# A change to a kernel

A Trainium2 kernel in Tile. Each change is traced through the code before it is run; then its result is given, and at the end why.

## The inputs

From the reference program:

~~~python
D_MODEL = 2048
BATCH = 1
SEQ = 256
DEPTH = 1
CHUNK = 64
NORM_EPS = 1e-6
GDN_HEADS = 8
GDN_HEAD_DIM = 128
GDN_WIDTH = GDN_HEADS * GDN_HEAD_DIM
GDN_CONV = 4
ATT_HEADS = 8
ATT_HEAD_DIM = 128
ATT_WIDTH = ATT_HEADS * ATT_HEAD_DIM
ATT_LEFT_CHUNKS = 8
BAND = (ATT_LEFT_CHUNKS + 1) * CHUNK
REL_MAX = 256
REL_SIZE = REL_MAX + CHUNK
D_FF = 5504
IN_SPLIT = (GDN_WIDTH, GDN_WIDTH, GDN_WIDTH, GDN_WIDTH, GDN_HEADS, GDN_HEADS,
            ATT_WIDTH, ATT_WIDTH, ATT_WIDTH, D_MODEL, D_MODEL)
IN_WIDTH = sum(IN_SPLIT)
kernel_name = "hybrid_gdn_chunkattn_macaron_block"
_drawn_inputs = setup_inputs
def setup_inputs(seed: int = 0) -> dict:
    key = jax.random.key(seed)
    ks = jax.random.split(key, 24)
    f32 = jnp.float32
    L = DEPTH
    nrm = lambda k, shape, fan_in: jax.random.normal(k, shape, f32) * (fan_in ** -0.5)
    gain = lambda k, shape: 1.0 + 0.02 * jax.random.normal(k, shape, f32)
    dt = jnp.exp(jax.random.uniform(ks[8], (L, GDN_HEADS), f32, math.log(1e-3), math.log(1e-1)))
    return {
        "x": jax.random.normal(ks[0], (BATCH, SEQ, D_MODEL), f32),
        "ffn1_norm": gain(ks[1], (L, D_MODEL)),
        "ffn1_w_gate": nrm(ks[2], (L, D_MODEL, D_FF), D_MODEL),
        "ffn1_w_up": nrm(ks[3], (L, D_MODEL, D_FF), D_MODEL),
        "ffn1_w_down": nrm(ks[4], (L, D_FF, D_MODEL), D_FF),
        "mix_norm": gain(ks[5], (L, D_MODEL)),
        "w_in": nrm(ks[6], (L, D_MODEL, IN_WIDTH), D_MODEL),
        "gdn_conv": nrm(ks[7], (L, GDN_CONV, 3 * GDN_WIDTH), GDN_CONV),
        "gdn_A_log": jnp.log(jax.random.uniform(ks[9], (L, GDN_HEADS), f32, 1.0, 16.0)),
        "gdn_dt_bias": dt + jnp.log(-jnp.expm1(-dt)),
        "gdn_out_norm": gain(ks[10], (L, GDN_HEAD_DIM)),
        "att_q_norm": gain(ks[11], (L, ATT_HEAD_DIM)),
        "att_k_norm": gain(ks[12], (L, ATT_HEAD_DIM)),
        "att_rel_bias": 0.1 * jax.random.normal(ks[13], (L, ATT_HEADS, REL_SIZE), f32),
        "w_branch_gdn": nrm(ks[14], (L, GDN_WIDTH, D_MODEL), GDN_WIDTH),
        "w_branch_att": nrm(ks[15], (L, ATT_WIDTH, D_MODEL), ATT_WIDTH),
        "w_out": nrm(ks[16], (L, D_MODEL, D_MODEL), D_MODEL),
        "ffn2_norm": gain(ks[17], (L, D_MODEL)),
        "ffn2_w_gate": nrm(ks[18], (L, D_MODEL, D_FF), D_MODEL),
        "ffn2_w_up": nrm(ks[19], (L, D_MODEL, D_FF), D_MODEL),
        "ffn2_w_down": nrm(ks[20], (L, D_FF, D_MODEL), D_FF),
    }
def setup_inputs(seed=0):
    import zlib
    import numpy as np
    out = dict(_drawn_inputs(seed))
    spreads = {}
    factors = {'ffn1_norm': 5.903,
     'mix_norm': 5.132,
     'gdn_out_norm': 8.0,
     'att_q_norm': 8.0,
     'att_k_norm': 8.0,
     'att_rel_bias': 29.238,
     'ffn2_norm': 22.304}
    for name, (base, spread) in spreads.items():
        noise = np.random.default_rng([zlib.crc32(name.encode()), seed]).standard_normal(out[name].shape)
        drawn = base * np.exp(spread * noise) if base else spread * noise
        out[name] = __import__('jax').numpy.asarray(drawn.astype(out[name].dtype))
    for name, factor in factors.items():
        out[name] = (out[name] * factor).astype(out[name].dtype)
    return out
~~~

## The kernel

This version passes the check below.

~~~python
import math
from contextlib import ExitStack
from itertools import chain
import numpy as np
import concourse.bass as bass
import concourse.tile as tile
from concourse import mybir
from concourse._compat import with_exitstack
F32 = mybir.dt.float32
F32R = mybir.dt.float32r
AF = mybir.ActivationFunctionType
ALU = mybir.AluOpType
AX = mybir.AxisListType
P = 128
T = 256
D = 2048
KD = D // P
FF = 5504
KF = FF // P
H = 8
W = H * P
EPS = 1e-6
BIG = 1e30
NB = 18
B32 = 32
ZG = (352, 352, 336)
@with_exitstack
def block_kernel(ctx: ExitStack, tc: tile.TileContext, a: dict, out: bass.AP):
    nc = tc.nc
    PS = bass.MemoryType.PSUM
    cp = ctx.enter_context(tc.tile_pool(name="const", bufs=1))
    hp = ctx.enter_context(tc.tile_pool(name="heap", bufs=NB))
    wp = ctx.enter_context(tc.tile_pool(name="wts", bufs=3))
    tp = ctx.enter_context(tc.tile_pool(name="tmp", bufs=2))
    sp = ctx.enter_context(tc.tile_pool(name="small", bufs=1))
    accp = ctx.enter_context(tc.tile_pool(name="acc", bufs=4, space=PS))
    corep = ctx.enter_context(tc.tile_pool(name="core", bufs=4, space=PS))
    def heap(shape, dt, name):
        return hp.tile(shape, dt, tag="h", name=name)
    def acc_bank(name):
        return accp.tile([P, 512], F32, tag="acc", name=name)
    def core_bank(name):
        return corep.tile([P, 512], F32, tag="core", name=name)
    def f32(ap):
        return ap.bitcast(F32)
    x_blk = []
    for b in range(2):
        t = heap([P, 8, T], F32, f"x{b}")
        for q in range(2):
            nc.sync.dma_start(t[:, 4 * q : 4 * q + 4, :], a["x"][:, 8 * b + 4 * q : 8 * b + 4 * q + 4, :])
        x_blk.append(t)
    def x(k):
        return x_blk[k // 8][:, k % 8, :]
    vec = cp.tile([P, a["vec"].shape[1]], F32, name="vec")
    nc.scalar.dma_start(vec, a["vec"])
    cst = cp.tile([P, 6, P], F32, name="cst")
    nc.scalar.dma_start(cst, a["cst"])
    ident, upper, lower, m_lo, m_up, ones = (cst[:, i, :] for i in range(6))
    hd = cp.tile([P, 2, H], F32, name="hd")
    nc.scalar.dma_start(hd, a["hd"].partition_broadcast(P))
    vcol = lambda i: vec[:, i : i + 1]
    V_N = (0, KD, 2 * KD)
    V_CONV = 3 * KD
    V_QN, V_KN, V_ON = (V_CONV + 96 + i for i in range(3))
    def rsqrt(dst, v, n, nm):
        s = tp.tile([P, T], F32, name=f"rs_s{nm}", tag="su", bufs=4)[:, :n]
        r = tp.tile([P, T], F32, name=f"rs_r{nm}", tag="su", bufs=4)[:, :n]
        nc.scalar.activation(s, v, AF.Sqrt)
        nc.vector.reciprocal(r, s)
        nc.vector.tensor_mul(s, r, r)
        nc.vector.tensor_mul(s, s, v)
        nc.vector.tensor_scalar(s, s, -0.5, 1.5, op0=ALU.mult, op1=ALU.add)
        nc.vector.tensor_mul(dst, r, s)
    class Xr:
        def __init__(self, nm, wi):
            self.nm, self.wi = nm, wi
            self.blk = []
            self.acc = sp.tile([P, T], F32, name=f"ssq{nm}", tag="ssq", bufs=1)
        def add(self, k):
            if k % 4 == 0:
                self.blk.append(heap([P, 4, 2, T], F32R, f"xr{self.nm}_{k}"))
            b = self.blk[-1][:, k % 4]
            w = vcol(V_N[self.wi] + k)
            nc.scalar.activation(b[:, 0, :], x(k), AF.Copy, scale=w)
            nc.vector.scalar_tensor_tensor(
                b[:, 1, :], x(k), w, f32(b[:, 0, :]), op0=ALU.mult, op1=ALU.subtract
            )
        def square(self, k):
            if k == 0:
                nc.gpsimd.tensor_mul(self.acc, x(k), x(k))
            else:
                sq = tp.tile([P, T], F32, name=f"sq{self.nm}_{k}", tag="sq")
                nc.gpsimd.tensor_mul(sq, x(k), x(k))
                nc.gpsimd.tensor_add(self.acc, self.acc, sq)
        def finish(self):
            ps = core_bank(f"nps{self.nm}")
            nc.tensor.matmul(ps[:, 0:T], ones, self.acc, start=True, stop=True)
            v = tp.tile([P, T], F32, name=f"nv{self.nm}", tag="su", bufs=4)
            nc.vector.tensor_scalar(v, ps[:, 0:T], 1.0 / D, EPS, op0=ALU.mult, op1=ALU.add)
            self.rb = sp.tile([P, T], F32, name=f"rb{self.nm}", tag="rb", bufs=2)
            rsqrt(self.rb, v, T, f"n{self.nm}")
        def by_token(self):
            ps = core_bank(f"nbs{self.nm}")
            self.rn = sp.tile([P, 2], F32, name=f"rn{self.nm}", tag="rn")
            for t in range(2):
                nc.tensor.transpose(ps[:, t * P : (t + 1) * P], self.rb[:, t * P : (t + 1) * P], ident)
                nc.vector.tensor_copy(self.rn[:, t : t + 1], ps[:, t * P : t * P + 1])
        def mov(self, k):
            return self.blk[k // 4][:, k % 4]
    uid = [0]
    def load_split(src, n):
        uid[0] += 1
        raw = wp.tile([P, 1024], F32, tag="raw", name=f"raw{uid[0]}", bufs=4)
        nc.sync.dma_start(raw[:, :n], src)
        wh = wp.tile([P, 1024], F32R, tag="wh", name=f"wh{uid[0]}")
        wl = wp.tile([P, 1024], F32R, tag="wl", name=f"wl{uid[0]}")
        nc.scalar.copy(wh[:, :n], raw[:, :n])
        nc.vector.tensor_sub(wl[:, :n], raw[:, :n], f32(wh[:, :n]))
        return wh, wl
    def run(gen):
        for _ in gen:
            pass
    def weave(core, fill):
        for n in core:
            for _ in range(n):
                next(fill, None)
    def gemm_t(ps, src, kt, mov):
        run(gemm_steps(ps, src, kt, mov))
    def gemm_steps(ps, src, kt, mov):
        k = 0
        for o in range(0, kt * P, 1024):
            n = min(1024, kt * P - o)
            wh, wl = load_split(src[:, o : o + n], n)
            for j in range(n // P):
                mv = mov(k)
                nc.tensor.matmul(
                    ps, wh[:, j * P : (j + 1) * P], mv.rearrange("p a t -> p (a t)"),
                    start=(k == 0), stop=False, skip_group_check=True,
                )
                nc.tensor.matmul(
                    ps[:, 0:T], wl[:, j * P : (j + 1) * P], mv[:, 0, :],
                    start=False, stop=(k == kt - 1), skip_group_check=True,
                )
                k += 1
            if k < kt:
                yield
    def gemm_n(pss, src, kt, mov, n):
        run(gemm_n_steps(pss, src, kt, mov, n))
    def gemm_n_steps(pss, src, kt, mov, n):
        per = 1024 // n
        k = 0
        for o in range(0, kt, per):
            c = min(per, kt - o)
            wh, wl = load_split(src[:, o * n : (o + c) * n], c * n)
            for j in range(c):
                mv = mov(k)
                whj, wlj = (w[:, j * n : (j + 1) * n] for w in (wh, wl))
                for t in range(2):
                    hi = mv[:, 0, t * P : (t + 1) * P]
                    lo = mv[:, 1, t * P : (t + 1) * P]
                    st, en = k == 0, k == kt - 1
                    nc.tensor.matmul(pss[t][:, :n], hi, whj, start=st, stop=False)
                    nc.tensor.matmul(pss[t][:, :n], hi, wlj, start=False, stop=False)
                    nc.tensor.matmul(pss[t][:, :n], lo, whj, start=False, stop=en)
                k += 1
            if k < kt:
                yield
    def gather(ps, nm):
        lo = tp.tile([P, T], F32, name=f"lo{nm}", tag="lo", bufs=3)
        nc.scalar.copy(lo, ps[:, T:])
        s = tp.tile([P, T], F32, name=f"su{nm}", tag="su", bufs=4)
        nc.vector.tensor_add(s, ps[:, 0:T], lo)
        return s
    def split_to(hi, lo, src):
        nc.scalar.copy(hi, src)
        nc.vector.tensor_sub(lo, src, f32(hi))
    def ffn(nm, xr, wg, wu, wd, after):
        hid = []
        for c in range(KF):
            if c % 4 == 0:
                hid.append(heap([P, 4, 2, T], F32R, f"hid{nm}_{c}"))
            pg = acc_bank(f"pg{nm}_{c}")
            gemm_t(pg, wg[c], KD, xr.mov)
            pu = acc_bank(f"pu{nm}_{c}")
            gemm_t(pu, wu[c], KD, xr.mov)
            if c == 0:
                xr.finish()
            g = gather(pg, f"g{nm}_{c}")
            nc.vector.tensor_mul(g, g, xr.rb)
            nc.scalar.activation(g, g, AF.Silu)
            u = gather(pu, f"u{nm}_{c}")
            nc.vector.tensor_mul(u, u, xr.rb)
            nc.vector.tensor_mul(u, u, g)
            hb = hid[-1][:, c % 4]
            split_to(hb[:, 0, :], hb[:, 1, :], u)
        for d in range(KD):
            ps = acc_bank(f"pd{nm}_{d}")
            gemm_t(ps, wd[d], KF, lambda k: hid[k // 4][:, k % 4])
            lo = tp.tile([P, T], F32, name=f"dl{nm}_{d}", tag="lo", bufs=3)
            nc.scalar.activation(lo, ps[:, T:], AF.Copy, scale=0.5)
            nc.vector.scalar_tensor_tensor(x(d), ps[:, 0:T], 0.5, x(d), op0=ALU.mult, op1=ALU.add)
            nc.vector.tensor_add(x(d), x(d), lo)
            if after:
                after.add(d)
                after.square(d)
            else:
                nc.sync.dma_start(out[:, d, :], x(d))
    def attention_project(xr, ab):
        nat = {nm: heap([P, 2, H, P], F32, f"att_{nm}") for nm in "qkv"}
        flat = nat["v"].rearrange("p t h d -> p t (h d)")
        c0 = 0
        for g, n in enumerate(ZG):
            pss = [acc_bank(f"pav{g}{t}") for t in range(2)]
            gemm_n(pss, a["wv"][:, c0 * KD : (c0 + n) * KD], KD, xr.mov, n)
            m = min(n, W - c0)
            for t in range(2):
                sc = xr.rn[:, t : t + 1]
                nc.scalar.activation(flat[:, t, c0 : c0 + m], pss[t][:, :m], AF.Copy, scale=sc)
                if m < n:
                    nc.scalar.activation(
                        ab[:, :, t, :], pss[t][:, m:n].rearrange("p (i h) -> p i h", i=2), AF.Copy, scale=sc
                    )
            c0 += n
        for i, nm in enumerate("qk"):
            for g in range(2):
                pss = [acc_bank(f"pa{nm}{g}{t}") for t in range(2)]
                gemm_n(pss, a["wa"][2 * i + g], KD, xr.mov, 512)
                for t in range(2):
                    nc.scalar.activation(
                        nat[nm][:, t, 4 * g : 4 * g + 4, :], pss[t].rearrange("p (h d) -> p h d", h=4),
                        AF.Copy, scale=xr.rn[:, t : t + 1],
                    )
        return nat
    def attention(nat, ob):
        bias = heap([P, 2, H, P], F32, "att_bias")
        nc.sync.dma_start(bias, a["bias"])
        nc.vector.memset(bias[0:64, 0, :, 64:128], -BIG)
        ss = sp.tile([P, 2, 2, H], F32, name="att_ss")
        for i, nm in enumerate("qk"):
            sqb = heap([P, 2, H, P], F32, f"asq{nm}")
            for t in range(2):
                sq = sqb[:, t]
                nc.scalar.activation(sq, nat[nm][:, t], AF.Square)
                nc.vector.reduce_sum(ss[:, i, t, :], sq, axis=AX.X)
                yield 1
        v = sp.tile([P, 2, 2, H], F32, name="att_v")
        nc.vector.tensor_scalar(v, ss, 1.0 / P, EPS, op0=ALU.mult, op1=ALU.add)
        r = sp.tile([P, 2, 2, H], F32, name="att_r")
        flat = lambda t: t.rearrange("p i t h -> p (i t h)")
        rsqrt(flat(r), flat(v), 32, "att")
        nc.vector.tensor_scalar_mul(r[:, 0], r[:, 0], P**-0.5)
        qk = sp.tile([P, 1], F32, name="att_qk")
        nc.vector.tensor_mul(qk, vcol(V_QN), vcol(V_KN))
        tr = {}
        yield 1
        for i, nm in enumerate("qk"):
            for t in range(2):
                nc.vector.tensor_mul(
                    nat[nm][:, t], nat[nm][:, t], r[:, i, t, :].unsqueeze(2).to_broadcast([P, H, P])
                )
            tr[nm] = heap([P, H, T], F32, f"att_{nm}T")
            for t in range(2):
                for g in range(2):
                    ps = core_bank(f"atr{nm}{t}{g}")
                    for j in range(4):
                        nc.tensor.transpose(ps[:, j * P : (j + 1) * P], nat[nm][:, t, 4 * g + j, :], ident)
                    dst = tr[nm][:, 4 * g : 4 * g + 4, t * P : (t + 1) * P]
                    src = ps.rearrange("p (h d) -> p h d", h=4)
                    if nm == "q":
                        nc.vector.tensor_scalar_mul(dst, src, qk)
                    else:
                        nc.scalar.copy(dst, src)
                    yield 1
        qT, kT, vn = tr["q"], tr["k"], nat["v"]
        scr = heap([P, 4, 4 * P], F32, "att_scr")
        it = 0
        for t in range(2):
            nk = (t + 1) * P
            hn = 4 // (t + 1)
            for h0 in range(0, H, hn):
                tag = f"{t}_{h0}"
                ps = core_bank(f"as{tag}")
                psv = ps.rearrange("p (h k) -> p h k", h=hn)
                for j in range(hn):
                    nc.tensor.matmul(
                        psv[:, j, :], qT[:, h0 + j, t * P : (t + 1) * P], kT[:, h0 + j, 0:nk], start=True, stop=True
                    )
                s = scr[:, it % 2].rearrange("p (h k) -> p h k", h=hn)
                ptT = scr[:, 2 + it % 2].rearrange("p (h a k) -> p h a k", h=hn, k=P)
                it += 1
                if t == 0:
                    nc.vector.tensor_add(s, psv, bias[:, 0, h0 : h0 + hn, :])
                else:
                    for j in range(2):
                        nc.vector.tensor_add(
                            s[:, :, j * P : (j + 1) * P], psv[:, :, j * P : (j + 1) * P], bias[:, 1 - j, h0 : h0 + hn, :]
                        )
                mx = sp.tile([P, hn], F32, name=f"mx{tag}", tag="mx", bufs=3)
                nc.vector.tensor_reduce(mx, s, axis=AX.X, op=ALU.max, negate=True)
                den = sp.tile([P, hn], F32, name=f"den{tag}", tag="den", bufs=3)
                for j in range(hn):
                    nc.scalar.activation(
                        s[:, j, :], s[:, j, :], AF.Exp, bias=mx[:, j : j + 1], accum_out=den[:, j : j + 1]
                    )
                nc.vector.reciprocal(den, den)
                for j in range(hn):
                    nc.vector.tensor_scalar_mul(s[:, j, :], s[:, j, :], den[:, j : j + 1])
                yield 1
                pt = core_bank(f"apt{tag}")
                sv = s.rearrange("p h (a k) -> p (h a) k", k=P)
                for j in range(4):
                    nc.tensor.transpose(pt[:, j * P : (j + 1) * P], sv[:, j, :], ident)
                nc.scalar.copy(scr[:, 2 + (it - 1) % 2], pt)
                yield 1
                po = core_bank(f"ao{tag}")
                for j in range(hn):
                    for b in range(t + 1):
                        nc.tensor.matmul(
                            po[:, j * P : (j + 1) * P], vn[:, b, h0 + j, :], ptT[:, j, b, :],
                            start=(b == 0), stop=(b == t),
                        )
                dst = ob[h0 // 4][:, h0 % 4 : h0 % 4 + hn, :, t * P : (t + 1) * P]
                src = po[:, 0 : hn * P].rearrange("p (h k) -> p h k", h=hn)
                split_to(dst[:, :, 0, :], dst[:, :, 1, :], src)
    def gdn_project(xr, blk):
        for i, nm in enumerate("qkv"):
            blk[nm] = heap([P, H, T], F32, f"gdn_{nm}")
            for h in range(H):
                ct = 8 * i + h
                ps = acc_bank(f"pc{ct}")
                yield from gemm_steps(ps, a["wc"][ct], KD, xr.mov)
                s = gather(ps, f"c{ct}")
                nc.vector.tensor_mul(s, s, xr.rb)
                y = tp.tile([P, T], F32, name=f"cy{ct}", tag="sq")
                cw = lambda j: vcol(V_CONV + 4 * ct + j)
                nc.scalar.activation(y, s, AF.Copy, scale=cw(3))
                for j in range(1, 4):
                    nc.vector.scalar_tensor_tensor(
                        y[:, j:], s[:, : T - j], cw(3 - j), y[:, j:], op0=ALU.mult, op1=ALU.add
                    )
                nc.scalar.activation(blk[nm][:, h, :], y, AF.Silu)
                yield
    def gdn_core(blk, ab, res):
        QT, KT, VT = blk["q"], blk["k"], blk["v"]
        S16 = [P, 2, H]
        def small(nm):
            return sp.tile(S16, F32, name=f"gs_{nm}")
        u = small("u")
        for t in range(2):
            nc.vector.tensor_add(u[:, t], ab[:, 0, t], hd[:, 1])
        e, den, s1, s2, pl = (small(n) for n in ("e", "den", "s1", "s2", "pl"))
        nc.scalar.activation(e, u, AF.Abs)
        nc.scalar.activation(e, e, AF.Exp, scale=-1.0)
        nc.vector.tensor_scalar_add(den, e, 2.0)
        nc.vector.reciprocal(den, den)
        nc.vector.tensor_mul(s1, e, den)
        nc.vector.tensor_mul(s2, s1, s1)
        nc.vector.tensor_scalar(pl, s2, 2.0 / 17, 2.0 / 15, op0=ALU.mult, op1=ALU.add)
        for c in (13, 11, 9, 7, 5, 3, 1):
            nc.vector.tensor_mul(pl, pl, s2)
            nc.vector.tensor_scalar_add(pl, pl, 2.0 / c)
        nc.vector.tensor_mul(pl, pl, s1)
        nc.vector.tensor_scalar_max(u, u, 0.0)
        nc.vector.tensor_add(u, u, pl)
        al = sp.tile([P, H], F32, name="gs_al")
        nc.scalar.activation(al, hd[:, 0], AF.Exp)
        g = small("g")
        for t in range(2):
            nc.vector.scalar_tensor_tensor(g[:, t], u[:, t], -1.0, al, op0=ALU.mult, op1=ALU.mult)
        beta = small("beta")
        nc.scalar.activation(beta, ab[:, 1], AF.Exp, scale=-1.0)
        nc.vector.tensor_scalar_add(beta, beta, 1.0)
        nc.vector.reciprocal(beta, beta)
        pG = core_bank("pG")
        for t in range(2):
            nc.tensor.matmul(pG[:, t * H : (t + 1) * H], upper, g[:, t], start=True, stop=True)
        nc.tensor.matmul(pG[:, 2 * H : 3 * H], lower, g[:, 0], start=True, stop=True)
        G = small("G")
        nc.vector.tensor_copy(G.rearrange("p t h -> p (t h)"), pG[:, 0 : 2 * H])
        eL = sp.tile([P, H], F32, name="gs_eL")
        nc.scalar.activation(eL, pG[:, 2 * H : 3 * H], AF.Exp)
        eG = small("eG")
        nc.scalar.activation(eG, G, AF.Exp)
        yield 1
        ss = sp.tile([P, 2, 2, H], F32, name="gdn_ss")
        sqb = heap([P, 4, 4, P], F32, "gdn_sq")
        for i, src in enumerate((KT, QT)):
            for t in range(2):
                for hh in range(2):
                    ps = core_bank(f"psq{i}{t}{hh}")
                    for j in range(4):
                        nc.tensor.transpose(ps[:, j * P : (j + 1) * P], src[:, 4 * hh + j, t * P : (t + 1) * P], ident)
                    sq = sqb[:, 2 * t + hh]
                    nc.scalar.activation(sq, ps.rearrange("p (h d) -> p h d", h=4), AF.Square)
                    nc.vector.reduce_sum(ss[:, i, t, 4 * hh : 4 * hh + 4], sq, axis=AX.X)
                    yield (t + hh) % 2
        qe = small("qe")
        nc.vector.tensor_scalar(qe, ss[:, 1], EPS, P * EPS, op0=ALU.add, op1=ALU.mult)
        kv = small("kv")
        nc.vector.tensor_scalar_add(kv, ss[:, 0], EPS)
        rk = small("rk")
        rsqrt(rk.rearrange("p t h -> p (t h)"), kv.rearrange("p t h -> p (t h)"), 16, "gk")
        brk, nbr2, nbg = (small(n) for n in ("brk", "nbr2", "nbg"))
        nc.vector.tensor_mul(brk, beta, rk)
        nc.vector.scalar_tensor_tensor(nbr2, brk, -1.0, rk, op0=ALU.mult, op1=ALU.mult)
        nc.vector.tensor_mul(nbg, nbr2, eG)
        E1 = heap([P, 2, H, P], F32, "gdn_E1")
        E2 = heap([P, 2, H, P], F32, "gdn_E2")
        for t in range(2):
            for hh in range(2):
                pB = core_bank(f"pB{t}{hh}")
                for j in range(4):
                    h = 4 * hh + j
                    nc.tensor.matmul(
                        pB[:, j * P : (j + 1) * P], g[:, t, h : h + 1].to_broadcast([P, P]), upper, start=True, stop=True
                    )
                for j in range(4):
                    h = 4 * hh + j
                    sl = pB[:, j * P : (j + 1) * P]
                    gc = G[:, t, h : h + 1]
                    nc.vector.scalar_tensor_tensor(E1[:, t, h], sl, gc, m_lo, op0=ALU.subtract, op1=ALU.max)
                    nc.vector.scalar_tensor_tensor(E2[:, t, h], sl, gc, m_up, op0=ALU.subtract, op1=ALU.min)
                yield 1
        for t in range(2):
            nc.scalar.activation(E1[:, t], E1[:, t], AF.Exp, scale=-1.0)
            nc.scalar.activation(E2[:, t], E2[:, t], AF.Exp)
        tk = lambda B, h, t: B[:, h, t * P : (t + 1) * P]
        grp = lambda ps: ps.rearrange("p (h d) -> p h d", h=4)
        units = lambda B: B.rearrange("p t h d -> p (t h) d")
        X = heap([P, 2 * H, P], F32, "gdn_X")
        Tt = heap([P, 2 * H, P], F32, "gdn_T")
        lw = heap([P, 2, B32 * B32], F32, "gdn_lw")
        ls = heap([P, 4, 512], F32, "gdn_ls")
        Xl = ls[:, 0].rearrange("p (c i) -> p c i", i=B32)
        nc.sync.dma_start(Xl, a["xid"])
        nc.gpsimd.memset(X, 0.0)
        nc.gpsimd.memset(Tt, 0.0)
        strips = [slice(b, b + B32) for b in range(0, P, B32)]
        for t in range(2):
            for hh in range(2):
                ps = core_bank(f"pkk{t}{hh}")
                for j in range(4):
                    h = 4 * hh + j
                    nc.tensor.matmul(ps[:, j * P : (j + 1) * P], tk(KT, h, t), tk(KT, h, t), start=True, stop=True)
                for j in range(4):
                    h = 4 * hh + j
                    nc.vector.scalar_tensor_tensor(
                        E1[:, t, h], ps[:, j * P : (j + 1) * P], nbr2[:, t, h : h + 1], E1[:, t, h],
                        op0=ALU.mult, op1=ALU.mult,
                    )
                yield 1
        A = units(E1)
        Dp = lw[:, 0].rearrange("p (j a u) -> p j a u", a=2, u=2 * H)
        L = lw[:, 1].rearrange("p (j i) -> p j i", i=B32)
        for n, b in enumerate(strips):
            src = A[b, :, b].rearrange("p u j -> p j u").unsqueeze(2).to_broadcast([B32, B32, 2, 2 * H])
            if n % 2:
                nc.gpsimd.tensor_copy(Dp[b], src)
            else:
                nc.scalar.copy(Dp[b], src)
        nc.vector.transpose(lw[:, 1], lw[:, 0])
        for j in range(B32 - 1):
            n, m = B32 - 1 - j, min(j + 1, 16)
            p = ls[:, 1, : m * n].rearrange("p (c i) -> p c i", i=n)
            nc.vector.tensor_mul(
                p, L[:, j, j + 1 :].unsqueeze(1).to_broadcast([P, m, n]), Xl[:, :m, j : j + 1].to_broadcast([P, m, n])
            )
            nc.vector.tensor_add(Xl[:, :m, j + 1 :], Xl[:, :m, j + 1 :], p)
            if j % 5 == 4:
                yield 1
        yield 1
        nc.vector.transpose(ls[:, 1], ls[:, 0])
        for n, b in enumerate(strips):
            dst = X[b, :, b].rearrange("p u (a c) -> p u a c", a=2)
            src = ls[b, 1].rearrange("p (c a u) -> p u a c", a=2, u=2 * H)
            if n % 2:
                nc.gpsimd.tensor_copy(dst, src)
            else:
                nc.scalar.copy(dst, src)
        for b in strips:
            nc.vector.transpose(Tt[b, :, b], X[b, :, b])
        yield 1
        Q = ls[:, 2:4].rearrange("p a (u c) -> p (a u) c", c=64)
        def double(nm, right, take):
            for g in range(2):
                ps = core_bank(f"pq{nm}{g}")
                for j in range(8):
                    u = 8 * g + j
                    r = right(Tt[:, u])
                    dst = ps[:, 64 * j : 64 * j + 64]
                    nc.tensor.matmul(
                        dst.rearrange("p (a c) -> p a c", a=2) if len(r.shape) == 3 else dst, A[:, u], r, start=True, stop=True
                    )
                nc.scalar.copy(Q[:, 8 * g : 8 * g + 8], ps.rearrange("p (u c) -> p u c", c=64))
                yield 1
            for g in range(2):
                ps = core_bank(f"pt{nm}{g}")
                for j in range(8):
                    u = 8 * g + j
                    nc.tensor.matmul(ps[:, 64 * j : 64 * j + 64], X[:, u], Q[:, u], start=True, stop=True)
                take(slice(8 * g, 8 * g + 8), ps.rearrange("p (u c) -> p u c", c=64))
                yield 1
        def take32(us, v):
            nc.scalar.copy(Tt[0:32, us, 32:64], v[0:32, :, 0:32])
            nc.vector.tensor_copy(Tt[64:96, us, 96:128], v[64:96, :, 32:64])
        def take64(us, v):
            nc.vector.tensor_copy(Tt[0:64, us, 64:128], v[0:64])
        yield from double(32, lambda t: t.rearrange("p (a b c) -> p a b c", a=2, b=2)[:, :, 1, :], take32)
        for g in range(4):
            ps = core_bank(f"px{g}")
            for j in range(4):
                nc.tensor.transpose(ps[:, j * P : (j + 1) * P], Tt[:, 4 * g + j], ident)
            nc.scalar.copy(X[0:64, 4 * g : 4 * g + 4, 0:64], grp(ps)[0:64, :, 0:64])
            yield g % 2
        yield from double(64, lambda t: t[:, 64:128], take64)
        for t in range(2):
            for hh in range(2):
                hs = slice(4 * hh, 4 * hh + 4)
                ps = core_bank(f"pqk{t}{hh}")
                for j in range(4):
                    h = 4 * hh + j
                    nc.tensor.matmul(ps[:, j * P : (j + 1) * P], tk(KT, h, t), tk(QT, h, t), start=True, stop=True)
                nc.vector.tensor_mul(E2[:, t, hs], grp(ps), E2[:, t, hs])
                pv = core_bank(f"pvt{t}{hh}")
                for j in range(4):
                    nc.tensor.transpose(pv[:, j * P : (j + 1) * P], tk(VT, 4 * hh + j, t), ident)
                for j in range(4):
                    h = 4 * hh + j
                    nc.scalar.activation(tk(VT, h, t), pv[:, j * P : (j + 1) * P], AF.Copy, scale=brk[:, t, h : h + 1])
                if t == 0:
                    pk = core_bank(f"pkt{hh}")
                    for j in range(4):
                        nc.tensor.transpose(pk[:, j * P : (j + 1) * P], tk(KT, 4 * hh + j, t), ident)
                    for j in range(4):
                        h = 4 * hh + j
                        nc.scalar.activation(tk(KT, h, 0), pk[:, j * P : (j + 1) * P], AF.Copy, scale=eL[:, h : h + 1])
                yield 1
        S = QT[:, :, 0:P]
        kd = KT[:, :, 0:P]
        o = E2
        for t in range(2):
            for hh in range(2):
                hs = slice(4 * hh, 4 * hh + 4)
                if t == 1:
                    p1 = core_bank(f"pks{hh}")
                    for j in range(4):
                        h = 4 * hh + j
                        nc.tensor.matmul(p1[:, j * P : (j + 1) * P], tk(KT, h, 1), S[:, h], start=True, stop=True)
                    for j in range(4):
                        h = 4 * hh + j
                        nc.vector.scalar_tensor_tensor(
                            tk(VT, h, 1), p1[:, j * P : (j + 1) * P], nbg[:, 1, h : h + 1], tk(VT, h, 1),
                            op0=ALU.mult, op1=ALU.add,
                        )
                    yield 1
                p2 = core_bank(f"py{t}{hh}")
                for j in range(4):
                    h = 4 * hh + j
                    nc.tensor.matmul(p2[:, j * P : (j + 1) * P], Tt[:, H * t + h], tk(VT, h, t), start=True, stop=True)
                nc.scalar.copy(VT[:, hs, t * P : (t + 1) * P], grp(p2))
                yield 1
                if t == 0:
                    p3 = core_bank(f"psS{hh}")
                    for j in range(4):
                        h = 4 * hh + j
                        nc.tensor.matmul(p3[:, j * P : (j + 1) * P], kd[:, h], tk(VT, h, 0), start=True, stop=True)
                    nc.scalar.copy(S[:, hs], grp(p3))
                p4 = core_bank(f"po{t}{hh}")
                for j in range(4):
                    h = 4 * hh + j
                    nc.tensor.matmul(p4[:, j * P : (j + 1) * P], E2[:, t, h], tk(VT, h, t), start=True, stop=True)
                if t == 0:
                    nc.vector.tensor_copy(o[:, 0, hs], grp(p4))
                else:
                    p5 = core_bank(f"pqs{hh}")
                    for j in range(4):
                        h = 4 * hh + j
                        nc.tensor.matmul(p5[:, j * P : (j + 1) * P], tk(QT, h, 1), S[:, h], start=True, stop=True)
                    for j in range(4):
                        h = 4 * hh + j
                        nc.scalar.activation(
                            o[:, 1, h], p5[:, j * P : (j + 1) * P], AF.Copy, scale=eG[:, 1, h : h + 1]
                        )
                    nc.vector.tensor_add(o[:, 1, hs], grp(p4), o[:, 1, hs])
                yield 1
        so = small("so")
        sqb = heap([P, 2, H, P], F32, "gdn_osq")
        for t in range(2):
            sq = sqb[:, t]
            nc.scalar.activation(sq, o[:, t], AF.Square)
            nc.vector.reduce_sum(so[:, t], sq, axis=AX.X)
        nc.vector.scalar_tensor_tensor(so, so, 1.0 / P, qe, op0=ALU.mult, op1=ALU.add)
        ro = small("ro")
        rsqrt(ro.rearrange("p t h -> p (t h)"), so.rearrange("p t h -> p (t h)"), 16, "go")
        res[:] = o, ro
    def z_project(xr, res):
        z = heap([P, 2, H, P], F32, "gdn_z")
        res.append(z)
        for g in range(2):
            pss = [acc_bank(f"pz{g}{t}") for t in range(2)]
            yield from gemm_n_steps(pss, a["wa"][4 + g], KD, xr.mov, 512)
            for t in range(2):
                nc.scalar.activation(
                    z[:, t, 4 * g : 4 * g + 4, :], pss[t].rearrange("p (h d) -> p h d", h=4),
                    AF.Silu, scale=xr.rn[:, t : t + 1],
                )
            yield
    def gdn_out(o, ro, z, oa):
        for t in range(2):
            for hh in range(2):
                for j in range(4):
                    h = 4 * hh + j
                    nc.vector.scalar_tensor_tensor(
                        o[:, t, h], o[:, t, h], ro[:, t, h : h + 1], z[:, t, h], op0=ALU.mult, op1=ALU.mult
                    )
                ps = core_bank(f"pot{t}{hh}")
                for j in range(4):
                    nc.tensor.transpose(ps[:, j * P : (j + 1) * P], o[:, t, 4 * hh + j], ident)
                src = ps.rearrange("p (h k) -> p h k", h=4)
                dst = oa[hh][:, :, :, t * P : (t + 1) * P]
                nc.scalar.activation(dst[:, :, 0, :], src, AF.Copy, scale=vcol(V_ON))
                nc.vector.scalar_tensor_tensor(
                    dst[:, :, 1, :], src, vcol(V_ON), f32(dst[:, :, 0, :]), op0=ALU.mult, op1=ALU.subtract
                )
                yield 1
    xr1 = Xr("1", 0)
    for k in range(KD):
        xr1.add(k)
    for k in range(KD):
        xr1.square(k)
    xr2 = Xr("2", 1)
    ffn("1", xr1, a["wg1"], a["wu1"], a["wd1"], xr2)
    xr2.finish()
    xr2.by_token()
    ob = [heap([P, 4, 2, T], F32R, f"ob{i}") for i in range(2)]
    ab = sp.tile([P, 2, 2, H], F32, name="gdn_ab")
    nat = attention_project(xr2, ab)
    blk = {}
    fill = gdn_project(xr2, blk)
    weave(attention(nat, ob), fill)
    run(fill)
    gates = []
    def branch_att():
        for d in range(KD):
            if d % 8 == 0:
                gates.append(heap([P, 8, T], F32, f"gate1{d}"))
            ps = acc_bank(f"pwb{d}")
            yield from gemm_steps(ps, a["wbr"][KD + d], H, lambda k: ob[k // 4][:, k % 4])
            lo = tp.tile([P, T], F32, name=f"wbl{d}", tag="lo", bufs=3)
            nc.scalar.copy(lo, ps[:, T:])
            nc.vector.tensor_add(gates[d // 8][:, d % 8, :], ps[:, 0:T], lo)
            yield
    def gate(i):
        for d in range(KD):
            if i == 0 and d % 8 == 0:
                gates.append(heap([P, 8, T], F32, f"gate0{d}"))
            ps = acc_bank(f"pgt{i}{d}")
            yield from gemm_steps(ps, a["wgt"][KD * i + d], KD, xr2.mov)
            s = gather(ps, f"gt{i}{d}")
            nc.vector.tensor_mul(s, s, xr2.rb)
            if i == 0:
                nc.scalar.activation(gates[2 + d // 8][:, d % 8, :], s, AF.Sigmoid)
            else:
                nc.scalar.activation(s, s, AF.Sigmoid)
                gd = gates[d // 8][:, d % 8, :]
                nc.vector.tensor_mul(gd, gd, s)
            yield
    zl, res = [], []
    fill = chain(branch_att(), z_project(xr2, zl), gate(1), gate(0))
    weave(gdn_core(blk, ab, res), fill)
    while not zl:
        next(fill)
    oa = [heap([P, 4, 2, T], F32R, f"oa{i}") for i in range(2)]
    weave(gdn_out(*res, zl[0], oa), fill)
    run(fill)
    mg = []
    for d in range(KD):
        if d % 4 == 0:
            mg.append(heap([P, 4, 2, T], F32R, f"mg{d}"))
        ps = acc_bank(f"pwa{d}")
        gemm_t(ps, a["wbr"][d], H, lambda k: oa[k // 4][:, k % 4])
        s = gather(ps, f"wa{d}")
        nc.vector.tensor_mul(s, s, gates[2 + d // 8][:, d % 8, :])
        nc.vector.tensor_add(s, s, gates[d // 8][:, d % 8, :])
        mb = mg[-1][:, d % 4]
        split_to(mb[:, 0, :], mb[:, 1, :], s)
    xr3 = Xr("3", 2)
    for d in range(KD):
        ps = acc_bank(f"pwo{d}")
        gemm_t(ps, a["wo"][d], KD, lambda k: mg[k // 4][:, k % 4])
        lo = tp.tile([P, T], F32, name=f"wol{d}", tag="lo", bufs=3)
        nc.scalar.copy(lo, ps[:, T:])
        nc.vector.tensor_add(x(d), x(d), ps[:, 0:T])
        nc.vector.tensor_add(x(d), x(d), lo)
        xr3.add(d)
        xr3.square(d)
    ffn("3", xr3, a["wg2"], a["wu2"], a["wd2"], None)
_ORDER = ["x", "vec", "cst", "xid", "hd", "bias", "wg1", "wu1", "wd1", "wa", "wv", "wc", "wgt", "wbr", "wo", "wg2", "wu2", "wd2"]
def _tiles_t(w):
    k, c = w.shape
    return np.ascontiguousarray(
        w.reshape(k // P, P, c // P, P).transpose(2, 1, 0, 3).reshape(c // P, P, k)
    )
def _tiles_n(w, n):
    k, c = w.shape
    return np.ascontiguousarray(
        w.reshape(k // P, P, c // n, n).transpose(2, 1, 0, 3).reshape(c // n, P, (k // P) * n)
    )
def _constants():
    i = np.arange(P)
    r, c = i[:, None], i[None, :]
    cst = np.zeros((P, 6, P), np.float32)
    cst[:, 0] = r == c
    cst[:, 1] = r <= c
    cst[:, 2] = r > c
    cst[:, 3] = np.where(c < r, 0.0, BIG)
    cst[:, 4] = np.where(r <= c, 0.0, -BIG)
    cst[:, 5] = 1.0
    xid = np.zeros((P, B32 // 2, B32), np.float32)
    c, i = np.arange(B32 // 2)[None, :, None], np.arange(B32)[None, None, :]
    xid[:] = i == r[:, :, None] % B32 // 16 * 16 + c
    return cst, xid
def _layout(i):
    one = {k: np.asarray(v)[0] for k, v in i.items()}
    cols = lambda v: v.reshape(-1, P).T
    m = {"x": np.ascontiguousarray(one["x"].T.reshape(KD, P, T).transpose(1, 0, 2))}
    conv = one["gdn_conv"].reshape(4, 24, P).transpose(2, 1, 0).reshape(P, 96)
    m["vec"] = np.ascontiguousarray(np.concatenate(
        [cols(one["ffn1_norm"]), cols(one["mix_norm"]), cols(one["ffn2_norm"]), conv,
         cols(one["att_q_norm"]), cols(one["att_k_norm"]), cols(one["gdn_out_norm"])], axis=1))
    m["cst"], m["xid"] = _constants()
    m["hd"] = np.ascontiguousarray(np.stack([one["gdn_A_log"], one["gdn_dt_bias"]]))
    q, k = np.arange(P)[:, None], np.arange(P)[None, :]
    rb = one["att_rel_bias"]
    m["bias"] = np.ascontiguousarray(
        np.stack([rb[:, q - k + 63 + P * j] if j else rb[:, np.maximum(q - k + 63, 0)] for j in range(2)]).transpose(2, 0, 1, 3))
    w = one["w_in"]
    s = np.cumsum([0, W, W, W, W, H, H, W, W, W, D, D])
    part = lambda j: w[:, s[j] : s[j + 1]]
    m["wa"] = np.concatenate([_tiles_n(part(j), 512) for j in (6, 7, 3)])
    v = np.concatenate([part(8), part(4), part(5)], axis=1)
    c = np.cumsum((0,) + ZG)
    m["wv"] = np.concatenate([_tiles_n(v[:, c[g] : c[g + 1]], n)[0] for g, n in enumerate(ZG)], axis=1)
    m["wc"] = _tiles_t(w[:, : s[3]])
    m["wgt"] = _tiles_t(w[:, s[9] :])
    m["wbr"] = np.concatenate([_tiles_t(one["w_branch_gdn"]), _tiles_t(one["w_branch_att"])])
    m["wo"] = _tiles_t(one["w_out"])
    for f, n in (("ffn1", "1"), ("ffn2", "2")):
        m["wg" + n] = _tiles_t(one[f + "_w_gate"])
        m["wu" + n] = _tiles_t(one[f + "_w_up"])
        m["wd" + n] = _tiles_t(one[f + "_w_down"])
    return m
def kernel(**inputs):
    import concourse.bacc as bacc
    from concourse.bass_utils import run_bass_kernel_spmd
    m = _layout(inputs)
    nc = bacc.Bacc("TRN2", target_bir_lowering=False, num_devices=1)
    args = {}
    for name in _ORDER:
        args[name] = nc.dram_tensor(name, m[name].shape, mybir.dt.from_np(m[name].dtype), kind="ExternalInput").ap()
    out = nc.dram_tensor("y", (P, KD, T), F32, kind="ExternalOutput").ap()
    with tile.TileContext(nc) as tc:
        block_kernel(tc, args, out)
    r = run_bass_kernel_spmd(nc, [{n: m[n] for n in _ORDER}], core_ids=[0])
    y = r.results[0]["y"]
    return np.ascontiguousarray(y.transpose(1, 0, 2).reshape(D, T).T)[None]
~~~

## The check

Each version is built for the chip and then run in the instruction-level simulator with its race detector on. The run must end, and the outputs must be finite and agree with the reference within bounds. A version can fail by a data race, a semaphore race, a deadlock, NaN or inf, wrong values, a read of memory that it has not written, or a refusal by the build. The simulator fills memory that was never written with NaN and refuses most reads of bytes that still belong to an earlier tile. Tile gives a tile its slot at its first write; tiles of one tag take their slots in the order in which the code first writes them, while other ready work may be reordered; a deadlock over slots is found when the kernel is built.

## Change 1, to the kernel above

~~~diff
--- before.py
+++ after.py
@@ -595,7 +595,6 @@
         res[:] = o, ro
     def z_project(xr, res):
         z = heap([P, 2, H, P], F32, "gdn_z")
-        res.append(z)
         for g in range(2):
             pss = [acc_bank(f"pz{g}{t}") for t in range(2)]
             yield from gemm_n_steps(pss, a["wa"][4 + g], KD, xr.mov, 512)
@@ -605,6 +604,7 @@
                     AF.Silu, scale=xr.rn[:, t : t + 1],
                 )
             yield
+        res.append(z)
     def gdn_out(o, ro, z, oa):
         for t in range(2):
             for hh in range(2):
@@ -666,7 +666,7 @@
                 nc.vector.tensor_mul(gd, gd, s)
             yield
     zl, res = [], []
-    fill = chain(branch_att(), z_project(xr2, zl), gate(1), gate(0))
+    fill = chain(branch_att(), gate(1), z_project(xr2, zl), gate(0))
     weave(gdn_core(blk, ab, res), fill)
     while not zl:
         next(fill)
~~~

### Trace

1. The diff, hunk by hunk.
   - Hunk 1 removes `res.append(z)` from before the `g` loop of `z_project`. The parameter `res` there is the list `zl`.
   - Hunk 2 puts it after both `g` trips, past the last `yield`. It is a Python list operation with no instruction.
   - Hunk 3 reorders `chain` to `branch_att(), gate(1), z_project, gate(0)`. This moves work on tags "h", "acc", "raw", "wh", "wl", "lo" and "su" relative to `gdn_core`.

2. Fill steps are counted. `branch_att` has kt=8, so its single chunk leaves k=8 and yields nothing inside; 16 trips give 16. A gate has two chunks per d, so one inner and one outer yield, 32 in all. `z_project` has per=2 and 8 chunks, so 7+1 per g, 16 in all. The total is 96.

3. `gdn_core` requests are summed: 1, then 4 (squares), 4 (pB), 4 (pkk), 6 (j=4,9,...,29), 1, 1, 4 (double), 2 (px), 4, 4 (pqk), 4 (t=0), 6 (t=1). That is 45. Before the change these covered `branch_att`, z and 13 gate steps; now they cover `branch_att` and 29 steps of `gate(1)`.

4. Does `while not zl: next(fill)` run out, or does `gdn_out` read an unwritten z? Steps 46 to 48 end the gate's yields and 49 to 64 are z's. Step 65 resumes past z's last yield, appends, and enters `gate(0)` up to its first inner yield. 65 is below 96, so no StopIteration. Both Silu writes for g=1 (`z[:, t, 4:8, :]`) were emitted before step 64's yield. Had the append stayed at the top, step 49 would have released the loop with z unwritten; the move prevents that.

5. Does `gate(1)` find its operands earlier? It reads `gates[d // 8][:, d % 8, :]`. At step 17 all 16 trips of `branch_att` have emitted `tensor_add(gates[...])`, and both list entries exist. For d=0, 8 and 15 the indices are 0/0, 1/0, 1/7. `gate(0)` appends entries 2 and 3 itself at d=0 and d=8, after `gate(1)`. `xr2.rb` and `xr2.rn` come from `finish` and `by_token` before the fill; the next "rb" tile is xr3's.

6. Heap slots (18), counting x 2, xr2 4, ob 2, blk 3 = 11. The first gate tile is written at step 1 and the second at step 9, giving 13. E1 and E2 make 15; ls, X, Tt make 18. Then lw is the nineteenth, after 13 steps, with ob still read by `branch_att` d=13 to 15. Is that a cycle? Those remaining matmuls, their "lo" tiles and adds write no new heap tile and read nothing of lw, so they can be scheduled, ob is released, and lw gets a slot. This part is unchanged by the diff.

7. After ob is released, two slots return: one goes to lw (18 live) and one stays free, so 17 plus lw's accounting must be redone: 19 minus 2 is 17 live. Formerly z brought this to 18. Now `gate(1)` claims no heap slot, so the peak after ob is released is 17. `gdn_osq` is first written when E1, X, Tt, lw and ls are past their last readers, now before z.

8. Later first writes are z, oa[0], gate00 (first gdn_out fill step completes d=0), oa[1], gate08. Live then: x 2, xr2 4, gates 2, E2 1, z 1, oa 2, new gates 2 = 14. Each fits without needing a later reader.

9. Tag "su" has 4 slots, and the core's `rsqrt` shares it with `gather`. The "gk" rsqrt comes near step 5, where `branch_att` takes no su tile. The "go" rsqrt comes after step 45, when `gate(1)` d=14 is halfway and has not gathered; d=13's `s` ends in its multiply into the gate. Apart from the `s` of `rsqrt`, which needs its own younger `r` and fits with it in the 4 slots, no su holder of the core or the gates waits for a younger su tile.

10. PSUM: "acc" has 4 banks. A gate holds one across a yield and z two; the chain runs its generators in sequence, so at most two groups are open, in separate banks. The core uses the other four banks. The Trainium skill's PSUM page warns that a `first_mm` clears bits over its whole bank and quadrants; the groups open across a yield never share a bank with core work, so none is cleared. The z group itself is emitted whole, same start and stop flags.

11. Numbers: `gd*s`, the z products and `gdn_out` take the same operands in the same per-tile order; only issue time moves. Engines and operand shapes are untouched.

12. Forecast: the riskiest access is `gdn_out` reading `z[:, t, h]`; it is closed by the append after the final Silu writes, and slot pressure only falls. Nothing found points to a failure.

Verdict before the run: it passes the check (chance of passing: 95 in 100).

### Result

The version passed the check.

## Why change 1 passed

A near version read memory that it had not written, or went out of bounds:

~~~text
RuntimeError: Attempt to read data for sbuf tensor gdn_z_11280 (id: 1701) accessed memory that's potentially conflicting with
  - gdn_ls_9854 (line 39, id: 1539)
~~~

From that version to this one:

~~~diff
--- before.py
+++ after.py
@@ -596,5 +596,4 @@
     def z_project(xr, res):
         z = heap([P, 2, H, P], F32, "gdn_z")
-        res.append(z)
         for g in range(2):
             pss = [acc_bank(f"pz{g}{t}") for t in range(2)]
@@ -606,4 +605,5 @@
                 )
             yield
+        res.append(z)
     def gdn_out(o, ro, z, oa):
         for t in range(2):
~~~

The order of generation carries the safety. `while not zl: next(fill)` is the only gate before `gdn_out` reads `z[:, t, h]`, and it tests a Python list, not a write. The core's yields request 45 fill steps. With `gate(1)` ahead, 16 go to `branch_att` and 29 to `gate(1)`; steps 46 to 48 finish that gate and 49 to 64 belong to `z_project`. The Silu writes come in steps 56 and 64. With `res.append(z)` after the loop, the list fills at step 65, so all four writes precede the first read.

In the near version the append stood before the `g` loop. The list filled at step 49, after one weight chunk and before any Silu. `gdn_out` then read z ahead of its writer. The message reports a read of `gdn_z` touching memory that conflicts with `gdn_ls`, another tile of the heap tag. The reader is likely the `scalar_tensor_tensor` in `gdn_out`, which the message does not name. Tile can only order a read after writes already traced; that rule follows from the code and the message.

In the earlier passing kernel the early append was harmless: z occupied steps 17 to 32, inside the 45.

On a chip. No chip run of this version is shown, and a pass in the simulator leaves that open.

The trace in hindsight. The forecast was right, and step 4 decided it: its 46 to 48, 49 to 64 and 65 all recount correctly, as do the 96 and 45 of steps 2 and 3.

Step 7 is false twice. "one goes to lw (18 live)": 18 occupied, less two ob, plus lw is 17. "Formerly z brought this to 18": in emission order z's first write came at step 24, while the last read of lw, through `L`, came before the core's 20th request, so the count stayed 17. Neither error touches the verdict.

The near version's message settles step 4's statement that a top append would expose an unwritten z. The pass settles the slot-pressure doubt for the build.

To carry over. When generators of filler work are reordered, count the steps to see where each consumer starts, and check that any Python flag releasing it is set only after the last write of the tile it hands over.
